# A change to a kernel

A Trainium2 kernel in raw Bass. Each change is traced through the code before it is run; then its result is given, and at the end why.

## The inputs

From the reference program:

~~~python
D_MODEL = 1024
BATCH = 1
SEQ = 2048
DEPTH = 1
N_MIXERS = 2
N_DIFF_LAYERS = (DEPTH + N_MIXERS - 1) // N_MIXERS
N_RET_LAYERS = DEPTH // N_MIXERS
DIFF_HEADS = 8
DIFF_HEAD_DIM = D_MODEL // DIFF_HEADS // 2
DIFF_V_DIM = 2 * DIFF_HEAD_DIM
Q_BLOCK = 128
NUM_BUCKETS = 32
MAX_EXACT = NUM_BUCKETS // 2
MAX_DISTANCE = 128
RET_HEADS = 4
RET_QK_DIM = D_MODEL
RET_HEAD_DK = RET_QK_DIM // RET_HEADS
RET_V_DIM = 2 * D_MODEL
RET_HEAD_DV = RET_V_DIM // RET_HEADS
RET_CHUNK = 128
RET_IN_DIM = 2 * RET_QK_DIM + 2 * RET_V_DIM
N_GROUPS = 4
EXPERTS_PER_GROUP = 8
N_EXPERTS = N_GROUPS * EXPERTS_PER_GROUP
TOP_K_INNER = 2
EXPERT_FF = D_MODEL // 2
ROW_BLOCK = 128
RMS_EPS = 1e-6
SUBLN_EPS = 1e-5
kernel_name = "hybrid_diffattn_retnet_hmoe"
_drawn_inputs = setup_inputs
def setup_inputs(seed: int = 0) -> dict:
    key = jax.random.key(seed)
    ks = jax.random.split(key, 20)
    def nrm(k, shape, scale):
        return jax.random.normal(k, shape, jnp.float32) * scale
    return {
        "x": nrm(ks[0], (BATCH, SEQ, D_MODEL), 1.0),
        "rel_bias_table": nrm(ks[1], (NUM_BUCKETS, DIFF_HEADS), 0.2),
        "norm_mix": 1.0 + nrm(ks[2], (DEPTH, D_MODEL), 0.01),
        "norm_ffn": 1.0 + nrm(ks[3], (DEPTH, D_MODEL), 0.01),
        "norm_final": 1.0 + nrm(ks[4], (D_MODEL,), 0.01),
        "diff_w_in": nrm(ks[5], (N_DIFF_LAYERS, D_MODEL, 3 * D_MODEL), D_MODEL ** -0.5),
        "diff_lambda_qk": nrm(ks[6], (N_DIFF_LAYERS, 4, DIFF_HEAD_DIM), 0.1),
        "diff_subln": 1.0 + nrm(ks[7], (N_DIFF_LAYERS, DIFF_V_DIM), 0.01),
        "diff_w_out": nrm(ks[8], (N_DIFF_LAYERS, D_MODEL, D_MODEL), D_MODEL ** -0.5),
        "ret_w_in": nrm(ks[9], (N_RET_LAYERS, D_MODEL, RET_IN_DIM), D_MODEL ** -0.5),
        "ret_w_out": nrm(ks[10], (N_RET_LAYERS, RET_V_DIM, D_MODEL), RET_V_DIM ** -0.5),
        "moe_w_group": nrm(ks[11], (DEPTH, D_MODEL, N_GROUPS), D_MODEL ** -0.5),
        "moe_b_group": nrm(ks[12], (DEPTH, N_GROUPS), 0.01),
        "moe_w_expert": nrm(ks[13], (DEPTH, D_MODEL, N_EXPERTS), D_MODEL ** -0.5),
        "moe_b_expert": nrm(ks[14], (DEPTH, N_EXPERTS), 0.01),
        "moe_w_gate": nrm(ks[15], (DEPTH, N_EXPERTS, D_MODEL, EXPERT_FF), D_MODEL ** -0.5),
        "moe_w_up": nrm(ks[16], (DEPTH, N_EXPERTS, D_MODEL, EXPERT_FF), D_MODEL ** -0.5),
        "moe_w_down": nrm(ks[17], (DEPTH, N_EXPERTS, EXPERT_FF, D_MODEL), EXPERT_FF ** -0.5),
    }
def setup_inputs(seed=0):
    import zlib
    import numpy as np
    out = dict(_drawn_inputs(seed))
    spreads = {}
    factors = {'norm_mix': 3.012,
     'norm_ffn': 3.744,
     'norm_final': 5.755,
     'diff_subln': 3.761,
     'moe_b_group': 7.57,
     'moe_b_expert': 4.816}
    for name, (base, spread) in spreads.items():
        noise = np.random.default_rng([zlib.crc32(name.encode()), seed]).standard_normal(out[name].shape)
        drawn = base * np.exp(spread * noise) if base else spread * noise
        out[name] = jnp.asarray(drawn.astype(out[name].dtype))
    for name, factor in factors.items():
        out[name] = (out[name] * factor).astype(out[name].dtype)
    return out
~~~

## The kernel

This version passes the check below. Parts that the changes do not touch are left out, as marked.

~~~python
from contextlib import ExitStack
import concourse.bass as bass
from concourse import mybir
F32 = mybir.dt.float32
F32R = mybir.dt.float32r
I32 = mybir.dt.int32
U32 = mybir.dt.uint32
ALU = mybir.AluOpType
ACT = mybir.ActivationFunctionType
AX = mybir.AxisListType
P = 128
SEQ = 2048
D = 1024
TILES = SEQ // P
KC = D // P
HEADS = 8
HALF = 64
NEG = -1e30
LOWEST = -3e38
LAMBDA_INIT = 0.8 - 0.6
POOL_NOT = 20
def gate(eng, sem, value, passed):
    eng.wait_ge(sem, value)
    eng.sem_inc(passed, 1)
FIRST_QUAD = 2
def load_q_quad(eng, scratch, place, h, j, landed):
    for hl in range(2):
        for lanes in (slice(0, HALF), slice(HALF, P)):
            eng.dma_start(place[lanes, hl].bitcast(F32),
                          scratch["qk"][h, hl, :, j * 512:(j + 1) * 512].rearrange("(m d) t -> d m t", m=2)
                          ).then_inc(landed, 16)
def project(nc, io, keep, scratch, sem):
    GROUPS = SEQ // 512
    WB = 256
# ... lines 35 to 124 stand in the diff
            with sp.Fori(0, VB - 1) as b:
                store_v(b, bass.ds(b * 2, 2))
            sp.wait_ge(filled, QK_FILLS + (VB - 1) * TILES + 1)
            load_q_quad(sp, scratch, keep["q_first"], 0, FIRST_QUAD, sem("b_q_in0"))
            sp.dma_start(keep["near_both"][:, 0, :], scratch["near"][0]).then_inc(k0_in, 16)
            store_v(VB - 1, slice(2 * (VB - 1), 2 * VB))
            for i in range(4):
# ... lines 132 to 324 stand in the diff
def attend(nc, io, keep, scratch, sem):
    SCALE = HALF ** -0.5
    NEAR = 2 * P
    WIDE = 1024
    QUADS = (FIRST_QUAD, 0, 3, 1)
    LEAD0, LEAD = 72, 104
    P0, P1 = 86 * 256, 24 * 256
    A_RING, V_LAG = 4, 2
    quads = [(h, j) for h in range(HEADS) for j in QUADS]
    rows = [(g, 4 * j + a) for g, (h, j) in enumerate(quads) for a in range(4)]
    pieces = []
    for r, (g, i) in enumerate(rows):
        w = (i + 1) * P
        for m in range(2):
            head = WIDE // 2 if w <= 3 * WIDE // 2 else WIDE
            for k0, n in [(0, w)] if w <= WIDE else [(0, head), (head, w - head)]:
                pieces.append((r, m, k0, n))
    units = [(g, k) for g, (h, j) in enumerate(quads) for k in range(4 * j + 4)]
    NG, NR, NC, NU = len(quads), len(rows), len(pieces), len(units)
    first_piece = [min(c for c in range(NC) if pieces[c][0] == r) for r in range(NR)]
# ... lines 345 to 363 left out
    slot_of = {c: n for n, cs in slots.items() for c in cs}
    def ring(capacity):
        at, live, offsets, frees, freed = 0, [], [], [], -1
        for r, (g, i) in enumerate(rows):
# ... lines 368 to 370 left out
            while any(o < at + w and at < o + n for _, o, n in live):
# ... lines 372 to 391 left out
    for n in range(BEGIN, END):
        if 0 <= n < NU:
            turn_of["T", n] = len(turns)
            turns.append(("T", n))
# ... lines 396 to 399 left out
    with ExitStack() as ctx:
        def sb(name, shape, dt=F32):
            return ctx.enter_context(nc.sbuf_tensor(name, shape, dt))
        k_st = (keep["k0"], sb("k_st", [P, 2, SEQ], F32R))
# ... lines 404 to 411 left out
        near = keep["near_both"]
# ... lines 413 to 423 left out
        ps_s = ctx.enter_context(nc.psum_tensor("ps_s", [P, 2, WIDE], F32))
        ps_t = ctx.enter_context(nc.psum_tensor("ps_t", [P, 2, 512], F32))
        ps_o = ctx.enter_context(nc.psum_tensor("ps_o", [P, 2, 512], F32))
        ident = keep["ident"]
# ... lines 428 to 430 left out
        inverted, coefed, scaled, mixed = s("inverted"), s("coefed"), s("scaled"), s("mixed")
        turned, t_out, summed = s("turned"), s("t_out"), s("summed")
# ... lines 433 to 440 left out
        passed = sem("passed")
# ... lines 442 to 446 left out
        def load_k(eng, h):
            for hl in range(2):
                eng.dma_start(k_st[h % 2][hl * HALF:(hl + 1) * HALF].bitcast(F32),
                              scratch["qk"][HEADS + h, hl].rearrange("(m d) t -> d m t", m=2)).then_inc(k_in[h % 2], 16)
# ... lines 451 to 458 left out
        def _(sp):
# ... lines 460 to 513 left out
        def _(pool):
            pool.memset(nil[:, :], 0.0).then_inc(nil_set, 1)
            for r in range(NR):
                pool.wait_ge(coefed, r + 1)
                for n, (c0, c1) in enumerate(parts(r)):
                    done = mixed_parts[r] + n + 1
# ... lines 520 to 557 left out
            def take(c):
                r, m, k0, n = pieces[c]
                g, i = rows[r]
                h = quads[g][0]
                last = k0 + n == (i + 1) * P
                n_near = min(n, NEAR) if last else 0
                far = n - n_near
                if c == first_piece[r]:
                    if r % 16 == 0:
                        dve.wait_ge(k_in[h % 2], 48 * (h // 2 + 1))
                    if p0_frees[r] >= 0:
                        dve.wait_ge(turned, turn_of["T", last_unit[rows[p0_frees[r]][0]]] + 1)
                    if p1_frees[r] >= 0:
                        dve.wait_ge(mixed, mixed_parts[p1_frees[r] + 1])
                p = (p0, p1)[m]
                dve.wait_ge(scored, c + 1)
                if far:
                    col = 0 if not last else 1
                    ins = nc.vector.tensor_scalar(p(r, k0, k0 + far), ps_s[:, c % 2, 0:far], SCALE, None,
                                                  ALU.mult, ALU.max, accum_out=top[:, r % 4, m, col:col + 1])
                if n_near:
                    ins = nc.vector.tensor_tensor_reduce(
                        p(r, k0 + far, k0 + n), ps_s[:, c % 2, far:n], near[:, h % 2, NEAR - n_near:NEAR],
                        SCALE, LOWEST, ALU.add, ALU.max, top[:, r % 4, m, 2:3])
                ins.then_inc(taken, 1)
# ... lines 583 to 702 left out
        def sb(name, shape, dt=F32):
            return ctx.enter_context(nc.sbuf_tensor(name, shape, dt))
# ... lines 705 to 730 left out
        own = sb("own", [P, 2, 2, EXPERTS])
        both = sb("both", [P, 2, EXPERTS])
        before = sb("before", [P, EXPERTS])
        rank = sb("rank", [P, 2, 2])
        junk = sb("junk", [P, 2, EXPERTS])
        slot_f, slot = sb("slot_f", [P, 2]), sb("slot", [P, 2, 2], I32)
# ... lines 737 to 753 left out
        ident, start = keep["ident"], sb("start", [P, EXPERTS])
# ... lines 755 to 758 left out
        x_in = [s("x_in0"), s("x_in1")]
        const_in, made, gain_in, gain_set, index_set = (
            s("const_in"), s("made"), s("gain_in"), s("gain_set"), s("index_set"))
        squared, summed, rooted, inverted, normed = (s(n) for n in ("squared", "summed", "rooted", "inverted", "normed"))
        turned, oT_hi_set, oT_lo_set, projected, x2_set = (s(n) for n in ("turned", "oT_hi", "oT_lo", "projected", "x2"))
# ... lines 764 to 772 left out
        passed = sem("passed")
        x_rows = io["x"].rearrange("o (t p) d -> (o t) p d", p=P)
        TURNED0, OT_LO0, PROJECTED0, X2_0, H2T0, ROUTED0, BOTH0, SLOT0, SUMMED0 = 2, 1, 2, 1, 1, 1, 1, 1, 1
# ... lines 776 to 1103 left out
def run_experts(nc, io, keep, scratch, sem, routing):
    with ExitStack() as ctx:
        def sb(name, shape, dt=F32):
            return ctx.enter_context(nc.sbuf_tensor(name, shape, dt, align_bytes=64))
# ... lines 1108 to 1115 left out
        table = sb("block_table", [1, P * COLS], I32)
# ... lines 1117 to 1119 left out
        xT_hi, xT_lo = sb("xT_hi", [P, D], F32R), sb("xT_lo", [P, D], F32R)
# ... lines 1121 to 1127 left out
        ps_y = ctx.enter_context(nc.psum_tensor("ps_y", [P, D], F32))
        ident = keep["ident"]
# ... lines 1130 to 1133 left out
        table_in, listed_in, x_in, x_turned = s("table_in"), s("listed_in"), s("x_in"), s("x_turned")
# ... lines 1135 to 1137 left out
        passed = sem("passed")
# ... lines 1139 to 1142 left out
        COL_EXPERT, COL_LIST, COL_NEXT, COL_FIRST, COL_BLOCKS, COL_HALF, COL_MOST = 0, 1, 2, 3, 4, 5, 7
# ... lines 1144 to 1225 left out
            def x_high(b):
                act.wait_ge(x_turned, b + (1 + X_TURNED0))
                nc.scalar.activation(xT_hi[:, :], ps_x[:, :], ACT.Copy).then_inc(x_hi_set, 1)
# ... lines 1229 to 1260 left out
        def _(dve):
# ... lines 1262 to 1280 left out
            def x_low(b):
                dve.wait_ge(x_hi_set, b + 1)
                nc.vector.tensor_tensor(xT_lo[:, :], ps_x[:, :], xT_hi[:, :].bitcast(F32), ALU.subtract).then_inc(x_lo_set, 1)
            def iteration(b, first):
                e = look(dve, b, COL_EXPERT, 0, EXPERTS - 1)
                more = look(dve, b, COL_NEXT, 0, 1)
                half = look(dve, b, COL_HALF, 0, 1)
# ... lines 1288 to 1305 left out
                nc.vector.tensor_tensor(hT_lo[:, :], ps_h[:, :], hT_hi[:, :].bitcast(F32), ALU.subtract).then_inc(h_lo_set, 1)
            for k in range(2):
                dve.wait_ge(sem(f"c_x2_out{k}"), 8 * TILES + 1)
                dve.wait_ge(sem(f"c_h2_out{k}"), 8 * TILES + 1)
# ... lines 1310 to 1317 left out
        def _(pe):
            route_tensor(pe)
            pe.sem_inc(x_turned, X_TURNED0)
            pe.sem_inc(y_taken, Y_TAKEN0)
            pe.sem_inc(d_used, D_USED0)
            def turn_x(b):
                pe.wait_ge(x_in, b * 16 + 16)
                for c in range(KC):
                    mm = pe.transpose(ps_x[:, c * P:(c + 1) * P], xg[:, c * P:(c + 1) * P], ident[:, :])
                mm.then_inc(x_turned, 1)
            def gate_up(b, ahead=None):
                pe.wait_ge(x_lo_set, b + 1)
                for c in range(KC):
# ... lines 1331 to 1334 left out
                    cs = slice(c * P, (c + 1) * P)
                    for k, (x, w) in enumerate(((xT_lo, gu_hi), (xT_hi, gu_lo), (xT_hi, gu_hi))):
                        for half in range(2):
                            mm = pe.matmul(ps_g[:, half, :], x[:, cs], w[:, c, half, :], start=c == 0 and k == 0,
                                           stop=c == KC - 1 and k == 2)
                    if c % GC == GC - 1:
                        mm.then_inc(gu_used, 1)
            def turn_h(b):
                pe.wait_ge(hid_set, b + 1)
                for f in range(FC):
                    mm = pe.transpose(ps_h[:, f * P:(f + 1) * P], hid[:, f * P:(f + 1) * P], ident[:, :])
                mm.then_inc(h_turned, 1)
            def down(k):
                pe.wait_ge(h_lo_set, k + H_LO0)
                pe.wait_ge(y_taken, k + (Y_TAKEN0 - 1))
                for f in range(FC):
                    if f % DC == 0:
                        pe.wait_ge(d_ready, k * DS + (f // DC + 1 + D_READY0 - DS))
                    fs = slice(f * P, (f + 1) * P)
                    for term, (h, w) in enumerate(((hT_lo, d_hi), (hT_hi, d_lo), (hT_hi, d_hi))):
                        for half in range(2):
                            hs = slice(half * 512, (half + 1) * 512)
                            mm = pe.matmul(ps_y[:, hs], h[:, fs], w[:, f, hs], start=f == 0 and term == 0,
                                           stop=f == FC - 1 and term == 2)
                    if f % DC == DC - 1:
                        mm.then_inc(d_used, 1)
# ... lines 1361 to 1365 left out
            with pe.Fori(1, n) as b:
# ... lines 1367 to 1370 left out
def finish(nc, io, keep, scratch, sem, out):
    with ExitStack() as ctx:
        def sb(name, shape, dt=F32):
            return ctx.enter_context(nc.sbuf_tensor(name, shape, dt))
        acc = sb("acc", [P, TILES, D])
        sq = sb("sq5", [P, D])
        g_row = sb("g5_row", [P, D])
        eps = sb("eps55", [P, 1])
        ss, rt, ri = sb("ss5", [P, TILES]), sb("rt5", [P, TILES]), sb("ri5", [P, TILES])
        s = lambda name: sem("e_" + name)
        g_in, eps_set = s("g_in"), s("eps")
        GROUPS = (0, 1, 2, 2, 3, 3, 3, 3, 4, 4, 4, 4, 5, 5, 5, 5)
        x_in = [s(f"x_in{k}") for k in range(6)]
        squared, rooted, inverted, done, stored = s("squared"), s("rooted"), s("inverted"), s("done"), s("stored")
        passed = sem("passed")
        block = ctx.enter_context(nc.Block())
        out_rows = out.rearrange("o (t p) d -> (o t) p d", p=P)
        x2_rows = scratch["x2"].rearrange("(t p) d -> t p d", p=P)
        @block.sync
        def _(sp):
            for t in range(TILES):
                sp.dma_start(acc[:, t, :], x2_rows[t]).then_inc(x_in[GROUPS[t]], 16)
                if t == 0:
                    sp.dma_start(g_row[:, :], io["norm_final"].rearrange("(o d) -> o d", o=1).to_broadcast([P, D])).then_inc(g_in, 16)
            for t in range(TILES):
                gate(sp, done, t + 1, passed)
                sp.dma_start(out_rows[t], acc[:, t, :]).then_inc(stored, 16)
            sp.wait_ge(stored, 16 * TILES)
        @block.gpsimd
        def _(pool):
            pool.memset(eps[:, :], 1e-6).then_inc(eps_set, 1)
        @block.scalar
        def _(act):
            act.wait_ge(eps_set, 1)
            for t in range(TILES):
                act.wait_ge(x_in[GROUPS[t]], 16 * GROUPS.count(GROUPS[t]))
                if t:
                    act.wait_ge(squared, t)
                nc.scalar.activation(sq[:, :], acc[:, t, :], ACT.Square, accum_out=ss[:, t:t + 1]).then_inc(squared, 1)
                act.wait_ge(squared, t + 1)
                nc.scalar.activation(rt[:, t:t + 1], ss[:, t:t + 1], ACT.Sqrt, bias=eps[:, 0:1], scale=1.0 / D).then_inc(rooted, 1)
        @block.vector
        def _(dve):
            dve.wait_ge(g_in, 16)
            for t in range(TILES):
                dve.wait_ge(rooted, t + 1)
                nc.vector.reciprocal(ri[:, t:t + 1], rt[:, t:t + 1]).then_inc(inverted, 1)
                dve.wait_ge(inverted, t + 1)
                nc.vector.scalar_tensor_tensor(out=acc[:, t, :], in0=acc[:, t, :], scalar=ri[:, t:t + 1], in1=g_row[:, :],
                                               op0=ALU.mult, op1=ALU.mult).then_inc(done, 1)
def build(nc, io, out):
    with ExitStack() as ctx:
        sems = {}
        def sem(name):
            if name not in sems:
                sems[name] = ctx.enter_context(nc.semaphore(name))
            return sems[name]
        def sb(name, shape, dt=F32):
            return ctx.enter_context(nc.sbuf_tensor(name, shape, dt))
        keep = {"ident": sb("ident", [P, P]), "ident_set": sem("ident_set")}
# ... lines 1431 to 1437 stand in the diff
            "h2": nc.dram_tensor("h2_rows", (SEQ + P, D), F32).ap(),
            "slots": nc.dram_tensor("slots", (SLOTS, 2), I32).ap(),
            "tab": nc.dram_tensor("tab", (P, COLS), I32).ap(),
        }
        ctx.enter_context(nc.sbuf_tensor("edge", [P, 24], F32, side="right"))
        p1 = ctx.enter_context(ExitStack())
        with nc.sbuf_tensor("w_raw", [P, KC, D // 4], F32, side="right") as w_raw:
            with nc.sbuf_tensor("stage", [P, 4, D], F32R, side="right") as stage:
                keep["w_raw"], keep["stage"] = w_raw, stage
        keep["p1_ring"] = p1.enter_context(nc.sbuf_tensor("p1_ring", [P, 24 * 256], F32, side="right"))
        with nc.sbuf_tensor("xt", [P, 4, D], F32, side="right") as xt:
            keep["xt"] = xt
        keep["o_t"] = keep["p1_ring"][:, 0:2 * D].rearrange("p (a d) -> p a d", a=2)
        wo_rest = keep["p1_ring"][:, 2 * D:(2 + KC // 2) * D].rearrange("p (c n) -> p c n", c=KC // 2)
        with nc.sbuf_tensor("wo_first", [P, KC // 2, D], F32, side="right") as wo_first:
            keep["wo_raw"] = (wo_first, wo_rest)
        k0 = ctx.enter_context(ExitStack())
        keep["k0"] = k0.enter_context(nc.sbuf_tensor("k0", [P, 2, SEQ], F32R, side="right"))
        with nc.sbuf_tensor("hn_place", [P, 2, KC, SEQ], F32):
            with nc.sbuf_tensor("q_first", [P, 2, 2, 512], F32R) as q_first:
                keep["q_first"] = q_first
                with nc.sbuf_tensor("w_place", [P, 2, D], F32):
                    with nc.sbuf_tensor("near_both", [P, 2, 2 * P], F32) as near_both:
                        keep["near_both"] = near_both
        project(nc, io, keep, scratch, sem)
        for name, shape in (("g2_row", [P, D]), ("w_r", [P, KC, ROUTES]), ("b_r", [P, ROUTES]), ("sub_g", [P, 1])):
            keep[name] = k0.enter_context(nc.sbuf_tensor(name, shape, F32, side="right"))
        attend(nc, io, keep, scratch, sem)
        with nc.sbuf_tensor("gu_raw", [P, 2, GS, GC, 2, FF], F32) as gu_raw:
            with nc.sbuf_tensor("gu_split_place", [P, 2, KC, 2, FF], F32):
                with nc.sbuf_tensor("d_raw", [P, DS, DC, D], F32) as d_raw:
                    keep["gu_raw"], keep["d_raw"] = gu_raw, d_raw
        with nc.sbuf_tensor("gu_first", [P, GS, GC, 2, FF], F32):
            routing = mix_and_route(nc, io, keep, scratch, sem)
        k0.close()
# ... lines 1473 to 1503 stand in the diff
~~~

## The check

Each version is built for the chip and then run in the instruction-level simulator with its race detector on. The run must end, and the outputs must be finite and agree with the reference within bounds. A version can fail by a data race, a semaphore race, a deadlock, NaN or inf, wrong values, a read of memory that it has not written, or a refusal by the build. The simulator fills memory that was never written with NaN and refuses most reads of bytes that still belong to an earlier tile.

## Change 1, to the kernel above

~~~diff
--- before.py
+++ after.py
@@ -35,90 +35,106 @@
     QKB = 2 * D // WB
     VB = D // WB
     BLOCKS = QKB + VB
+    PAIRS = KC // 2
     x_rows = io["x"].rearrange("o (t p) d -> (o t) p d", p=P)
-    w_rows = io["diff_w_in"].rearrange("o (c p) n -> p (o c) n", p=P)
+    w_blocks = io["w_in_blocks"]
     with ExitStack() as ctx:
         def sb(name, shape, dt=F32):
             return ctx.enter_context(nc.sbuf_tensor(name, shape, dt))
-        hnT_hi = sb("hnT_hi", [P, KC, SEQ], F32R)
-        hnT_lo = sb("hnT_lo", [P, KC, SEQ], F32R)
+        xT_hi = sb("xT_hi_all", [P, KC, SEQ], F32R)
+        with nc.sbuf_tensor("xT_raw", [P, KC, SEQ], F32) as xT_raw:
+            pass
+        xT_lo = sb("xT_lo_all", [P, KC, SEQ], F32R)
         w_raw, stage = keep["w_raw"], keep["stage"]
         w_hi = sb("w_hi", [P, 2, KC, WB], F32R)
         w_lo = sb("w_lo", [P, 2, KC, WB], F32R)
-        g_row = sb("g_row", [P, D])
-        xt, k0 = keep["xt"], keep["k0"]
-        skewed = xt[:, 0:2, :].rearrange("p a d -> p (a d)")
-        unskewed = xt[:, 2:4, :].rearrange("p a d -> p (a d)")
-        onehot, z = sb("onehot", [32, 2 * P]), sb("z", [HEADS, 3 * P])
-        table, z0, flip = sb("table", [32, HEADS]), sb("z0", [HEADS, 1]), sb("flip", [P, P])
-        sumsq = sb("sumsq", [P, 2, 4])
-        root = sb("root", [P, 2, 4])
-        rstd = sb("rstd", [P, 2, 4])
+        xt = keep["xt"]
+        near = xt[:, 0:2, :].rearrange("p a d -> p (a d)")
+        rows_scale = xt[:, 2:4, :].rearrange("p a d -> p (a d)")
+        scaled_out = sb("scaled_out", [P, 2, 512])
+        g_col, far_bias = sb("g_col", [P, KC]), sb("far_bias", [P, HEADS])
+        sumsq, root, rstd = sb("sumsq", [P, TILES]), sb("root", [P, TILES]), sb("rstd", [P, TILES])
         eps, warm = sb("eps", [P, 1]), sb("warm", [P, 1])
-        junk = hnT_lo[:, :, (TILES - 1) * P:]
         ps = ctx.enter_context(nc.psum_tensor("ps1", [P, 8, 512], F32))
         ident = keep["ident"]
         s = lambda name: sem("a_" + name)
+        xT_in = [s(f"xT_in{g}") for g in range(GROUPS)]
         x_in = [s(f"x_in{i}") for i in range(4)]
+        w0_in = [s("w0_in0"), s("w0_in1")]
         g_in, eps_set, w_in, w_split = s("g_in"), s("eps_set"), s("w_in"), s("w_split")
-        squared, rooted, inverted, normed = s("squared"), s("rooted"), s("inverted"), s("normed")
-        turned, hn_hi, hn_lo = s("turned"), s("hn_hi"), s("hn_lo")
-        filled, out_hi, out_lo, w_hi_set = s("filled"), s("out_hi"), s("out_lo"), s("w_hi_set")
+        squared, rooted, inverted = s("squared"), s("rooted"), s("inverted")
+        scale_out, scale_in = s("scale_out"), s("scale_in")
+        x_hi, x_lo = s("x_hi"), s("x_lo")
+        filled, scaled, out_hi, out_lo, w_hi_set = s("filled"), s("scaled"), s("out_hi"), s("out_lo"), s("w_hi_set")
         stored = [s(f"stored{i}") for i in range(4)]
-        tab_in, z_set, moved, flipped, flip_set = s("tab_in"), s("z_set"), s("moved"), s("flipped"), s("flip_set")
+        near_in, near_set, near_out = s("near_in"), s("near_set"), s("near_out")
         k0_in = sem("b_k_in0")
         passed = sem("passed")
         ident_set = keep["ident_set"]
         block = ctx.enter_context(nc.Block())
         BANKS = 8
-        AHEAD = (3, 5, 7, 8)
-        TURNED0, HN_LO0, NORMED0, INVERTED0, SQUARED0 = 4, 2, 1, 1, 1
         QK_FILLS = QKB * BANKS
         V_FILLS = VB * TILES
-        def x_tile(g, i):
-            return (xt if g % 2 == 0 else stage.bitcast(F32))[:, i, :]
-        def turned_tile(t):
-            return ps[:, (t % 2) * 2:(t % 2) * 2 + 2, :].rearrange("p a (b t) -> p (a b) t", t=P)
-        def roots(g):
-            return 4 + g
-        def ahead(t):
-            return AHEAD[t] if t < len(AHEAD) else AHEAD[-1] + t - len(AHEAD) + 1
+        def group(g):
+            return slice(g * 512, (g + 1) * 512)
+        def pair(j):
+            return slice(2 * j, 2 * j + 2)
+        def x_row(t):
+            return stage.bitcast(F32)[:, t, :] if t < 4 else xt[:, t % 2, :]
+        def x_row_in(t):
+            return (x_in[t % 4], 16) if t < 4 else (x_in[t % 2], 16 * (t // 2))
         @block.sync
         def _(sp):
-            sp.dma_start(table[:, :], io["rel_bias_table"]).then_inc(tab_in, 16)
-            sp.dma_start(onehot[:, :], io["bucket_of_distance"][:, 0:2 * P]).then_inc(tab_in, 16)
-            sp.dma_start(g_row[:, :], io["norm_mix"].to_broadcast([P, D])).then_inc(g_in, 16)
-            for g in range(GROUPS):
-                if g == 2:
-                    sp.wait_ge(z_set, 3)
-                    sp.dma_start(scratch["z"], z[:, :]).then_inc(moved, 16)
-                for i in range(4):
-                    if g >= 2:
-                        sp.wait_ge(turned, (g - 2) * 4 + i + 1 + TURNED0)
-                    sp.dma_start(x_tile(g, i), x_rows[g * 4 + i]).then_inc(x_in[g % 2 * 2 + i // 2], 16)
-            sp.wait_ge(turned, 12 + TURNED0)
-            sp.wait_ge(moved, 16)
-            zt = scratch["z"]
-            sp.dma_start(skewed.rearrange("p (h c) -> p h c", h=HEADS),
-                         bass.AP(tensor=zt.tensor, offset=0, ap=[[1, P], [3 * P, HEADS], [1, 2 * P]])).then_inc(tab_in, 16)
-            sp.wait_ge(z_set, 7)
-            sp.dma_start(scratch["near"].rearrange("h p c -> p h c"),
-                         unskewed.rearrange("p (h c) -> p h c", h=HEADS)).then_inc(moved, 16)
-            with sp.Fori(0, QKB) as b:
+            def load_xT(g, first, last):
+                sp.dma_start(xT_raw[:, first:last, group(g)], io["x_by_group"][g, :, first:last, :]).then_inc(xT_in[g], 16)
+            def load_w0(half):
+                cs = slice(half * KC // 2, (half + 1) * KC // 2)
+                sp.dma_start(w_raw[:, cs, :], w_blocks[0, :, cs, :]).then_inc(w0_in[half], 16)
+            sp.dma_start(g_col[:, :], io["norm_mix_cols"]).then_inc(g_in, 16)
+            load_w0(0)
+            load_xT(0, 0, 2)
+            load_w0(1)
+            for j in range(1, PAIRS):
+                load_xT(0, 2 * j, 2 * j + 2)
+            for g in range(1, GROUPS):
+                load_xT(g, 0, KC // 2)
+                load_xT(g, KC // 2, KC)
+            sp.dma_start(far_bias[:, :], io["far_bias"]).then_inc(near_in, 16)
+            def spread(g):
+                gate(sp, inverted, g + 1, passed)
+                sp.dma_start(scratch["rstd"][g * 4:(g + 1) * 4].rearrange("t p -> p t"), rstd[:, g * 4:(g + 1) * 4],
+                             allow_slow_non_contiguous=True).then_inc(scale_out, 16)
+                gate(sp, scale_out, 16 * (g + 1), passed)
+                sp.dma_start(rows_scale[:, group(g)],
+                             scratch["rstd"][g * 4:(g + 1) * 4].rearrange("(o t) p -> o (t p)", o=1).to_broadcast([P, 512])
+                             ).then_inc(scale_in, 16)
+            def store(dst, n):
+                sp.dma_start(dst[:, :, (n // 2) * 512:(n // 2) * 512 + 512],
+                             stage[:, n % 4, :].bitcast(F32).rearrange("p (h t) -> p h t", h=2)).then_inc(stored[n % 4], 16)
+            def store_first(n):
+                sp.wait_ge(out_lo, n + 1)
+                store(scratch["qk"][n % 2].rearrange("h p t -> p h t"), n)
+            spread(0)
+            spread(1)
+            for g in range(2, GROUPS):
+                store_first(2 * g - 4)
+                store_first(2 * g - 3)
+                spread(g)
+            for n in range(4, 8):
+                store_first(n)
+            with sp.Fori(1, QKB) as b:
                 for n in range(8):
-                    sp.wait_ge(out_lo, b * 8 + (BANKS + n + 1))
-                    dst = scratch["qk"][bass.ds(b * 2 + n % 2, 1)].rearrange("o h p t -> p (o h) t")
-                    sp.dma_start(dst[:, :, (n // 2) * 512:(n // 2) * 512 + 512],
-                                 stage[:, n % 4, :].bitcast(F32).rearrange("p (h t) -> p h t", h=2)).then_inc(stored[n % 4], 16)
+                    sp.wait_ge(out_lo, b * 8 + (n + 1))
+                    store(scratch["qk"][bass.ds(b * 2 + n % 2, 1)].rearrange("o h p t -> p (o h) t"), n)
             for i in range(4):
                 sp.wait_ge(stored[i], 16 * QK_FILLS // 4 + 1)
-            sp.wait_ge(moved, 32)
+            sp.wait_ge(near_out, 16)
             for hl in range(2):
-                sp.dma_start(k0[hl * HALF:(hl + 1) * HALF].bitcast(F32),
+                sp.dma_start(keep["k0"][hl * HALF:(hl + 1) * HALF].bitcast(F32),
                              scratch["qk"][HEADS, hl].rearrange("(m d) t -> d m t", m=2)).then_inc(k0_in, 16)
             def store_v(b, first):
                 for n in range(TILES):
-                    sp.wait_ge(out_lo, b * TILES + (BANKS + QK_FILLS + n + 1))
+                    sp.wait_ge(out_lo, b * TILES + (QK_FILLS + n + 1))
                     dst = scratch["v"][first, n].rearrange("h p e -> p h e")
                     sp.dma_start(dst, stage[:, n % 4, 0:WB].bitcast(F32).rearrange("p (h e) -> p h e", h=2)
                                  ).then_inc(stored[n % 4], 16)
@@ -132,193 +148,214 @@
                 sp.wait_ge(stored[i], 16 * (QK_FILLS + V_FILLS) // 4 + 1)
         @block.gpsimd
         def _(pool):
+            pool.memset(eps[:, :], 1e-6).then_inc(eps_set, 1)
             pool.memset(ident[:, :], 1.0).then_inc(ident_set, 1)
             pool.wait_ge(ident_set, 1)
             pool.affine_select(out=ident[:, :], in_=ident[:, :], compare_op=ALU.is_equal, fill=0.0, base=0,
                                pattern=[[-1, P]], channel_multiplier=1).then_inc(ident_set, 1)
-            pool.memset(eps[:, :], 1e-6).then_inc(eps_set, 1)
-            pool.memset(flip[:, :], 1.0).then_inc(flip_set, 1)
-            pool.wait_ge(flip_set, 1)
-            pool.affine_select(out=flip[:, :], in_=flip[:, :], compare_op=ALU.is_equal, fill=0.0, base=-(P - 1),
-                               pattern=[[1, P]], channel_multiplier=1).then_inc(flip_set, 1)
-            with pool.Fori(0, BLOCKS) as b:
+            def load_w(b, at):
                 gate(pool, w_split, b + 1, passed)
-                pool.dma_start(w_raw[:, :, :], w_rows[:, :, bass.ds(b * WB, WB)]).then_inc(w_in, 16)
+                pool.dma_start(w_raw[:, :, :], w_blocks[at].rearrange("o p c n -> p (o c) n")).then_inc(w_in, 16)
+            load_w(1, slice(1, 2))
+            load_w(2, slice(2, 3))
+            pool.wait_ge(squared, TILES)
+            pool.dma_start(near, io["near_bias"]).then_inc(near_in, 16)
+            pool.wait_ge(near_set, HEADS)
+            pool.dma_start(scratch["near"].rearrange("h p c -> p h c"),
+                           near.rearrange("p (h c) -> p h c", h=HEADS)).then_inc(near_out, 16)
+            with pool.Fori(3, BLOCKS) as b:
+                load_w(b, bass.ds(b, 1))
         @block.scalar
         def _(act):
-            act.sem_inc(squared, 1)
             act.wait_ge(eps_set, 1)
-            def measure(t):
-                g, i = t // 4, t % 4
-                act.wait_ge(x_in[g % 2 * 2 + i // 2], g // 2 * 32 + 32)
-                act.wait_ge(squared, t + SQUARED0)
-                nc.scalar.activation(junk, x_tile(g, i).rearrange("p (c e) -> p c e", c=KC), ACT.Square,
-                                     accum_out=sumsq[:, g % 2, i:i + 1]).then_inc(squared, 1)
-                if g == 0 or i == 3:
-                    own = slice(i, i + 1) if g == 0 else slice(0, 4)
-                    act.wait_ge(squared, t + 1 + SQUARED0)
-                    if g >= 2:
-                        act.wait_ge(inverted, roots(g - 2) + INVERTED0)
-                    nc.scalar.activation(root[:, g % 2, own], sumsq[:, g % 2, own], ACT.Sqrt, bias=eps[:, 0:1],
-                                         scale=1.0 / D).then_inc(rooted, 1)
             nc.scalar.activation(warm[:, :], eps[:, :], ACT.Sqrt, bias=eps[:, 0:1], scale=1.0)
-            for t in range(AHEAD[0]):
-                measure(t)
-            for t in range(TILES):
-                act.wait_ge(turned, t + 1 + TURNED0)
-                nc.scalar.activation(hnT_hi[:, :, t * P:(t + 1) * P], turned_tile(t), ACT.Copy).then_inc(hn_hi, 1)
-                for u in range(ahead(t), min(ahead(t + 1), TILES)):
-                    measure(u)
-            def take(fill, n, slot_uses, dst, src):
-                act.wait_ge(filled, fill + 1)
+            def load_row(t):
+                act.dma_start(x_row(t), x_rows[t]).then_inc(x_row_in(t)[0], 16)
+            def x_high(g, j):
+                if g == 0:
+                    act.wait_ge(xT_in[0], 16 * (j + 1))
+                else:
+                    act.wait_ge(xT_in[g], 16 * (j // 2 + 1))
+                nc.scalar.activation(xT_hi[:, pair(j), group(g)], xT_raw[:, pair(j), group(g)], ACT.Copy).then_inc(x_hi, 1)
+            def w0_high(half):
+                act.wait_ge(w0_in[half], 16)
+                for c in range(half * KC // 2, (half + 1) * KC // 2):
+                    ins = nc.scalar.activation(w_hi[:, 0, c, :], w_raw[:, c, :], ACT.Copy, scale=g_col[:, c:c + 1])
+                ins.then_inc(w_hi_set, 1)
+            def measure(g):
+                for t in range(4 * g, 4 * g + 4):
+                    act.wait_ge(*x_row_in(t))
+                    nc.scalar.activation(x_row(t), x_row(t), ACT.Square, accum_out=sumsq[:, t:t + 1]).then_inc(squared, 1)
+                    if 4 <= t < TILES - 2:
+                        act.wait_ge(squared, t + 1)
+                        load_row(t + 2)
+                act.wait_ge(squared, 4 * g + 4)
+                nc.scalar.activation(root[:, 4 * g:4 * g + 4], sumsq[:, 4 * g:4 * g + 4], ACT.Sqrt, bias=eps[:, 0:1],
+                                     scale=1.0 / D).then_inc(rooted, 1)
+            def take(fill, n, slot_uses):
+                act.wait_ge(scaled, fill)
                 act.wait_ge(stored[n % 4], slot_uses + 1)
-                nc.scalar.activation(dst, src, ACT.Copy).then_inc(out_hi, 1)
-            with act.Fori(0, QKB) as b:
+                nc.scalar.activation(stage[:, n % 4, 0:512], scaled_out[:, n % 2, :], ACT.Copy).then_inc(out_hi, 1)
+            act.wait_ge(g_in, 16)
+            w0_high(0)
+            x_high(0, 0)
+            w0_high(1)
+            for j in range(1, PAIRS):
+                x_high(0, j)
+            for j in range(PAIRS):
+                x_high(1, j)
+            for t in range(6):
+                load_row(t)
+            for j in range(PAIRS):
+                x_high(2, j)
+            measure(0)
+            for j in range(PAIRS):
+                x_high(3, j)
+            measure(1)
+            for n in range(2):
+                take(n + 1, n, 0)
+            measure(2)
+            for n in range(2, 4):
+                take(n + 1, n, 0)
+            measure(3)
+            for n in range(4, 8):
+                take(n + 1, n, 16)
+            with act.Fori(1, QKB) as b:
                 for n in range(8):
-                    take(b * 8 + n + 1, n, b * 32 + 16 * (n // 4), stage[:, n % 4, 0:512], ps[:, (n + 4) % 8, :])
-            act.wait_ge(out_lo, BANKS + QK_FILLS)
+                    take(b * 8 + n + 1, n, b * 32 + 16 * (n // 4))
             with act.Fori(0, VB) as b:
                 for n in range(TILES):
                     act.wait_ge(filled, b * TILES + (QK_FILLS + n + 2))
                     act.wait_ge(stored[n % 4], b * 64 + (QKB * 32 + 16 * (n // 4) + 1))
-                    nc.scalar.activation(stage[:, n % 4, 0:WB].bitcast(F32), ps[:, (n + 4) % 8, 0:WB], ACT.Copy).then_inc(out_lo, 1)
+                    nc.scalar.activation(stage[:, n % 4, 0:WB].bitcast(F32), ps[:, n % 8, 0:WB], ACT.Copy,
+                                         scale=rstd[:, n:n + 1]).then_inc(out_lo, 1)
         @block.vector
         def _(dve):
-            dve.sem_inc(out_lo, BANKS)
-            dve.sem_inc(hn_lo, 2)
-            for one in [w_split, inverted, normed, *stored]:
+            for one in [w_split, *stored]:
                 dve.sem_inc(one, 1)
-            dve.wait_ge(flipped, 1)
-            nc.vector.tensor_copy(z0[:, :], ps[0:HEADS, 5, 0:1]).then_inc(z_set, 1)
-            dve.wait_ge(z_set, 1)
-            nc.vector.tensor_scalar(z[:, 0:2 * P], ps[0:HEADS, 5, 0:2 * P], z0[:, 0:1], HALF ** 0.5,
-                                    ALU.subtract, ALU.mult).then_inc(z_set, 1)
-            dve.wait_ge(z_set, 2)
-            nc.vector.memset(z[:, 2 * P:3 * P], NEG).then_inc(z_set, 1)
-            dve.wait_ge(g_in, 16)
-            def scale(t):
-                g, i = t // 4, t % 4
-                if g == 0 or i == 0:
-                    own, done = (slice(i, i + 1), i + 1) if g == 0 else (slice(0, 4), roots(g))
-                    dve.wait_ge(rooted, done)
-                    if g >= 2:
-                        dve.wait_ge(normed, (g - 1) * 4 + NORMED0)
-                    nc.vector.reciprocal(rstd[:, g % 2, own], root[:, g % 2, own]).then_inc(inverted, 1)
-                    dve.wait_ge(inverted, done + INVERTED0)
-                nc.vector.scalar_tensor_tensor(out=x_tile(g, i), in0=x_tile(g, i), scalar=rstd[:, g % 2, i:i + 1],
-                                               in1=g_row[:, :], op0=ALU.mult, op1=ALU.mult).then_inc(normed, 1)
+            def x_low(g, j):
+                dve.wait_ge(x_hi, g * PAIRS + j + 1)
+                nc.vector.tensor_tensor(xT_lo[:, pair(j), group(g)], xT_raw[:, pair(j), group(g)],
+                                        xT_hi[:, pair(j), group(g)].bitcast(F32), ALU.subtract).then_inc(x_lo, 1)
+            def w_low(slot, c):
+                return nc.vector.scalar_tensor_tensor(out=w_lo[:, slot, c, :], in0=w_raw[:, c, :], scalar=g_col[:, c:c + 1],
+                                                      in1=w_hi[:, slot, c, :].bitcast(F32), op0=ALU.mult, op1=ALU.subtract)
             def split(b, slot, freed=None):
-                dve.wait_ge(w_in, b * 16 + 16)
+                dve.wait_ge(w_in, b * 16)
                 if freed is not None:
                     dve.wait_ge(filled, freed + 1)
-                nc.vector.tensor_copy(w_hi[:, slot], w_raw[:, :, :]).then_inc(w_hi_set, 1)
-                dve.wait_ge(w_hi_set, b + 1)
-                nc.vector.tensor_tensor(w_lo[:, slot], w_raw[:, :, :], w_hi[:, slot].bitcast(F32),
-                                        ALU.subtract).then_inc(w_split, 1)
-            def take(fill, dst, hi, src):
+                for c in range(KC):
+                    ins = nc.vector.tensor_scalar(w_hi[:, slot, c, :], w_raw[:, c, :], g_col[:, c:c + 1], None, ALU.mult)
+                ins.then_inc(w_hi_set, 1)
+                dve.wait_ge(w_hi_set, b + 2)
+                for c in range(KC):
+                    ins = w_low(slot, c)
+                ins.then_inc(w_split, 1)
+            def invert(g):
+                dve.wait_ge(rooted, g + 1)
+                nc.vector.reciprocal(rstd[:, 4 * g:4 * g + 4], root[:, 4 * g:4 * g + 4]).then_inc(inverted, 1)
+            def scale(fill, n):
+                dve.wait_ge(filled, fill + 1)
+                dve.wait_ge(scale_in, 16 * (n // 2 + 1))
+                nc.vector.tensor_tensor(scaled_out[:, n % 2, :], ps[:, n % 8, :], rows_scale[:, group(n // 2)],
+                                        ALU.mult).then_inc(scaled, 1)
+            def low(fill, n):
                 dve.wait_ge(out_hi, fill)
-                nc.vector.tensor_tensor(dst, src, hi.bitcast(F32), ALU.subtract).then_inc(out_lo, 1)
-            def take_block(b, first):
+                nc.vector.tensor_tensor(stage[:, n % 4, 512:1024], scaled_out[:, n % 2, :],
+                                        stage[:, n % 4, 0:512].bitcast(F32), ALU.subtract).then_inc(out_lo, 1)
+                dve.wait_ge(out_lo, fill)
+            def take_block(first):
                 for n in range(8):
-                    take(first + n + 1, stage[:, n % 4, 512:1024], stage[:, n % 4, 0:512], ps[:, (n + 4) % 8, :])
-            scale(0)
-            scale(1)
-            for t in range(TILES):
-                dve.wait_ge(hn_hi, t + 1)
-                if t >= TILES - 1:
-                    dve.wait_ge(squared, TILES + SQUARED0)
-                nc.vector.tensor_tensor(hnT_lo[:, :, t * P:(t + 1) * P], turned_tile(t),
-                                        hnT_hi[:, :, t * P:(t + 1) * P].bitcast(F32), ALU.subtract).then_inc(hn_lo, 1)
-                if t + 2 < TILES:
-                    scale(t + 2)
-                if t == 1:
-                    split(0, 0)
-            for k in range(4):
-                if k == 2:
-                    split(1, 1, 0)
-                dve.wait_ge(flipped, 2 + k // 2)
-                nc.vector.tensor_copy(unskewed[:, k * 512:(k + 1) * 512], ps[:, 2 + k % 2, :]).then_inc(z_set, 1)
-            take_block(0, 0)
+                    scale(first + n + 1, n)
+                    low(first + n + 1, n)
+            dve.wait_ge(g_in, 16)
+            for half in range(2):
+                dve.wait_ge(w_hi_set, half + 1)
+                for c in range(half * KC // 2, (half + 1) * KC // 2):
+                    ins = w_low(0, c)
+            ins.then_inc(w_split, 1)
+            for g in range(3):
+                for j in range(PAIRS):
+                    x_low(g, j)
+            split(1, 1)
+            for j in range(PAIRS):
+                x_low(3, j)
+            invert(0)
+            for g in range(GROUPS):
+                scale(2 * g + 1, 2 * g)
+                scale(2 * g + 2, 2 * g + 1)
+                if g + 1 < GROUPS:
+                    invert(g + 1)
+                if g == GROUPS - 1:
+                    dve.wait_ge(near_in, 32)
+                    for h in range(HEADS):
+                        nc.vector.tensor_scalar(near[:, h * 2 * P:(h + 1) * 2 * P], near[:, h * 2 * P:(h + 1) * 2 * P],
+                                                far_bias[:, h:h + 1], HALF ** 0.5, ALU.subtract, ALU.mult).then_inc(near_set, 1)
+                low(2 * g + 1, 2 * g)
+                low(2 * g + 2, 2 * g + 1)
             split(2, 0, 8)
-            take_block(1, 8)
+            take_block(8)
             with dve.Fori(1, QKB // 2) as b2:
                 for half in range(2):
                     split(b2 * 2 + half + 1, 1 - half, b2 * 16 + half * 8)
-                    take_block(b2 * 2 + half, b2 * 16 + half * 8)
+                    take_block(b2 * 16 + half * 8)
             for b in range(VB):
                 if b + 1 < VB:
                     split(QKB + b + 1, (b + 1) % 2, QK_FILLS + b * TILES)
         @block.tensor
         def _(pe):
-            pe.wait_ge(ident_set, 2)
-            pe.sem_inc(turned, 4)
             pe.sem_inc(filled, 1)
-            pe.wait_ge(tab_in, 32)
-            pe.matmul(ps[0:HEADS, 5, 0:2 * P], table[:, :], onehot[:, :], start=True, stop=True).then_inc(flipped, 1)
-            TERMS = ((w_lo, hnT_hi), (w_hi, hnT_lo), (w_hi, hnT_hi))
-            def term(half, n, k):
-                w, h = TERMS[k]
-                for c in range(KC):
-                    mm = pe.matmul(ps[:, (n + 4) % 8, :], w[:, half, c, (n % 2) * P:(n % 2 + 1) * P],
-                                   h[:, c, (n // 2) * 512:(n // 2 + 1) * 512], start=k == 0 and c == 0,
-                                   stop=k == 2 and c == KC - 1)
-                if k == 2:
+            TERMS = ((w_hi, xT_hi), (w_lo, xT_hi), (w_hi, xT_lo))
+            def product(half, n, k, c):
+                w, x = TERMS[k]
+                mm = pe.matmul(ps[:, n % 8, :], w[:, half, c, (n % 2) * P:(n % 2 + 1) * P], x[:, c, group(n // 2)],
+                               start=k == 0 and c == 0, stop=k == 2 and c == KC - 1)
+                if k == 2 and c == KC - 1:
                     mm.then_inc(filled, 1)
-            def first_term(n, k):
-                if n == 0 and k == 0:
-                    pe.wait_ge(w_split, 2)
-                    pe.wait_ge(z_set, 2)
-                if n % 2 == 0 and k == 0:
-                    pe.wait_ge(hn_hi, n // 2 * 4 + 4)
-                if n % 2 == 0 and k == 1:
-                    pe.wait_ge(hn_lo, n // 2 * 4 + 4 + HN_LO0)
-                term(0, n, k)
-            for t in range(TILES):
-                pe.wait_ge(normed, t + 1 + NORMED0)
-                if t >= 2:
-                    pe.wait_ge(hn_lo, t - 1 + HN_LO0)
-                for c in range(KC):
-                    mm = pe.transpose(ps[:, (t % 2) * 2 + c // 4, (c % 4) * P:(c % 4 + 1) * P],
-                                      x_tile(t // 4, t % 4)[:, c * P:(c + 1) * P], ident[:, :])
-                mm.then_inc(turned, 1)
-                if t >= 4:
-                    first_term((t - 4) // 3, (t - 4) % 3)
-            pe.wait_ge(hn_lo, TILES + HN_LO0)
-            pe.wait_ge(tab_in, 48)
-            pe.wait_ge(flip_set, 2)
-            for n in range(4, 8):
-                if n < 6:
-                    pe.wait_ge(z_set, 3 + 2 * (n - 4))
-                    for k in range(2):
-                        q = 2 * (n - 4) + k
-                        mm = pe.matmul(ps[:, 2 + k, :], flip[:, :], skewed[:, q * 512:(q + 1) * 512], start=True, stop=True)
-                    mm.then_inc(flipped, 1)
-                if n == 6:
-                    pe.wait_ge(z_set, 7)
+            for g in range(GROUPS):
                 for k in range(3):
-                    first_term(n, k)
+                    for n in (2 * g, 2 * g + 1):
+                        for c in range(KC):
+                            if n % 2 == 0 and c % 2 == 0 and k != 1:
+                                pe.wait_ge((x_hi, None, x_lo)[k], g * PAIRS + c // 2 + 1)
+                            if n == 0 and k == 0 and c % (KC // 2) == 0:
+                                pe.wait_ge(w_hi_set, c // (KC // 2) + 1)
+                            if n == 0 and k == 1 and c == 0:
+                                pe.wait_ge(w_split, 2)
+                            product(0, n, k, c)
             def block_of(b, half, first):
                 pe.wait_ge(w_split, b + 2)
                 for n in range(8):
-                    pe.wait_ge(out_lo, first + n + 1)
+                    pe.wait_ge(scaled, first + n - 7)
                     for k in range(3):
-                        term(half, n, k)
+                        for c in range(KC):
+                            product(half, n, k, c)
             block_of(1, 1, 8)
             with pe.Fori(1, QKB // 2) as b2:
                 for half in range(2):
                     block_of(b2 * 2 + half, half, b2 * 16 + half * 8)
-            with pe.Fori(0, VB // 2) as b2:
+            def block_of_v(b, half, bank_free):
+                pe.wait_ge(w_split, b + (QKB + 2))
+                for n in range(TILES):
+                    bank_free(n)
+                    k = 0
+                    for w, x in TERMS:
+                        for c in range(KC):
+                            mm = pe.matmul(ps[:, n % 8, 0:WB], x[:, c, n * P:(n + 1) * P], w[:, half, c, :],
+                                           start=k == 0, stop=k == 23)
+                            k += 1
+                    mm.then_inc(filled, 1)
+            def free_of_first(n):
+                if n < 8:
+                    pe.wait_ge(scaled, QK_FILLS - 7 + n)
+                else:
+                    pe.wait_ge(out_lo, QK_FILLS + n - 7)
+            block_of_v(0, 0, free_of_first)
+            block_of_v(1, 1, lambda n: pe.wait_ge(out_lo, QK_FILLS + TILES + n - 7))
+            with pe.Fori(1, VB // 2) as b2:
                 for half in range(2):
-                    pe.wait_ge(w_split, b2 * 2 + (QKB + half + 2))
-                    for n in range(TILES):
-                        pe.wait_ge(out_lo, b2 * (2 * TILES) + (QK_FILLS + half * TILES + n + 1))
-                        k = 0
-                        for w, h in TERMS:
-                            for c in range(KC):
-                                mm = pe.matmul(ps[:, (n + 4) % 8, 0:WB], h[:, c, n * P:(n + 1) * P], w[:, half, c, :],
-                                               start=k == 0, stop=k == 23)
-                                k += 1
-                        mm.then_inc(filled, 1)
+                    block_of_v(b2 * 2 + half, half,
+                               lambda n, half=half: pe.wait_ge(out_lo, b2 * (2 * TILES) + (QK_FILLS + half * TILES + n - 7)))
 EXPERTS = 32
 GROUPS_E = 4
 ROUTES = GROUPS_E + EXPERTS
@@ -1431,7 +1468,7 @@
         scratch = {
             "qk": nc.dram_tensor("qk", (2 * HEADS, 2, P, SEQ), F32).ap(),
             "v": nc.dram_tensor("v", (HEADS, TILES, P, P), F32).ap(),
-            "z": nc.dram_tensor("z_rows", (HEADS, 3 * P), F32).ap(),
+            "rstd": nc.dram_tensor("rstd_rows", (TILES, P), F32).ap(),
             "near": nc.dram_tensor("near_rows", (HEADS, P, 2 * P), F32).ap(),
             "o": nc.dram_tensor("o_rows", (SEQ, D), F32).ap(),
             "x2": nc.dram_tensor("x2_rows", (SEQ + P, D), F32).ap(),
@@ -1473,31 +1510,43 @@
         p1.close()
         run_experts(nc, io, keep, scratch, sem, routing)
         finish(nc, io, keep, scratch, sem, out)
-_INS = ["x", "rel_bias_table", "norm_mix", "norm_ffn", "norm_final", "diff_w_in", "diff_lambda_qk", "diff_subln",
+_INS = ["x", "norm_ffn", "norm_final", "diff_lambda_qk", "diff_subln",
         "diff_w_out", "moe_w_group", "moe_b_group", "moe_w_expert", "moe_b_expert", "moe_w_gate", "moe_w_up",
         "moe_w_down"]
-def distance_buckets(buckets=32, most=128):
+def near_biases(table, most=128):
     import math
     import numpy as np
-    distance = np.maximum(2 * P - 1 - np.arange(3 * P), 0)
+    buckets = table.shape[0]
+    rel = P + np.arange(P)[:, None] - np.arange(2 * P)[None, :]
+    distance = np.maximum(rel, 0)
     exact = buckets // 2
     f = np.maximum(distance, exact).astype(np.float32)
     far = exact + (np.log(f / exact) / math.log(most / exact) * (buckets - exact)).astype(np.int32)
     bucket = np.where(distance < exact, distance, np.minimum(far, buckets - 1))
-    return (np.arange(buckets)[:, None] == bucket[None, :]).astype(np.float32)
+    near = np.where(rel[:, None, :] >= 0, table[bucket].transpose(0, 2, 1), np.float32(NEG))
+    return near.reshape(P, -1).astype(np.float32)
+def laid_out(inputs):
+    import numpy as np
+    x = np.asarray(inputs["x"]).reshape(SEQ, D)
+    w = np.asarray(inputs["diff_w_in"]).reshape(KC, P, 12, 256)
+    table = np.asarray(inputs["rel_bias_table"])
+    return {
+        "x_by_group": x.reshape(4, 512, KC, P).transpose(0, 3, 2, 1),
+        "w_in_blocks": w.transpose(2, 1, 0, 3),
+        "norm_mix_cols": np.asarray(inputs["norm_mix"]).reshape(KC, P).T,
+        "near_bias": near_biases(table),
+        "far_bias": np.broadcast_to(table[-1], (P, HEADS)),
+    }
 def kernel(**inputs):
     import numpy as np
     import concourse.bacc as bacc
     from concourse.bass_utils import run_bass_kernel_spmd as run
     nc = bacc.Bacc("TRN2", target_bir_lowering=False, num_devices=1)
     arrays, io = {}, {}
-    for name in _INS:
-        a = np.ascontiguousarray(inputs[name])
+    for name, value in [(name, inputs[name]) for name in _INS] + list(laid_out(inputs).items()):
+        a = np.ascontiguousarray(value)
         arrays["in_" + name] = a
         io[name] = nc.dram_tensor("in_" + name, a.shape, mybir.dt.from_np(a.dtype), kind="ExternalInput").ap()
-    a = distance_buckets()
-    arrays["in_bucket_of_distance"] = a
-    io["bucket_of_distance"] = nc.dram_tensor("in_bucket_of_distance", a.shape, F32, kind="ExternalInput").ap()
     out = nc.dram_tensor("out", (1, SEQ, D), F32, kind="ExternalOutput").ap()
     build(nc, io, out)
     return run(nc, [arrays], core_ids=[0]).results[0]["out"]
~~~

### Trace

1. The hunks, in order.
   - `project` setup: `xT_raw` shares its address with `xT_lo`. `scaled_out`, `g_col`, `far_bias`, `rows_scale` and `near` are new. New semaphores are `xT_in[4]`, `w0_in[2]`, `x_hi`, `x_lo`, `scale_in`, `scale_out`, `scaled`, `near_*`. The offset of 8 on `out_lo` goes.
   - sync: loads transposed x, spreads `rstd` through DRAM, stores q/k from `stage`.
   - gpsimd: loads w blocks from 1, and loads and stores `near`.
   - scalar: `x_high`, `w0_high`, `load_row`, `measure`, `take`, then the V copies scaled by `rstd`. The line `act.wait_ge(out_lo, BANKS + QK_FILLS)` is removed.
   - vector: `x_low`, `split`, `scale`, `low`.
   - tensor: no transposes; banks are `n % 8`.
   - `build` and `kernel`: scratch `rstd`, inputs laid out on the host.

2. Space. Does the left side grow? The two 64 KiB arrays and the two 16 KiB w arrays keep their sizes. `scaled_out` adds 4 KiB; `g_row` (4 KiB), `onehot` (1 KiB), `z` (1.5 KiB) and `flip` (0.5 KiB) go. It shrinks. The 8 KiB `q_first` place still matches `w_hi` slot 0, since `w_hi` still follows two 64 KiB arrays.

3. `xT_raw` and `xT_lo` at one address. `x_low` reads raw and writes the same elements at the same offsets, after `dve.wait_ge(x_hi, g * PAIRS + j + 1)`, so the scalar read of raw is done. Pair j of group g is touched by no other pair. Closed. x without gain times w with gain, then times rstd per token, equals the old product; V multiplies rows by `rstd[:, n:n + 1]`, where partition is token. Closed.

4. Weights of block 0. `w0_high` halves raise `w_hi_set` to 1 and 2, and DVE forms `w_lo` after each. `w_split` starts at 1 and reaches 2, which frees `load_w(1)`. `split(1, 1)` waits `w_in` 16, raises `w_hi_set` to 3 and waits 1 + 2 = 3. `split(2, 0, 8)` waits `filled` 9 = 1 + 8 fills. The counts agree.

5. The rstd cycle. `spread(0)` needs `inverted` 1; `scale(1, 0)` needs `scale_in` 16. `invert(1)` comes after `scale(2, 1)`, and its `rooted` 2 comes from `measure(1)`, before the first `take`. `invert(2)` follows fills 3 and 4, and `measure(2)` follows takes of fills 1 and 2. `spread(2)` first waits for `out_lo` 2, which DVE gives in g = 0. `invert(3)` needs `measure(3)`, after takes 3 and 4. No cycle. Two `scale_in` DMAs are not in flight together at a deciding wait, because `invert(1)` follows the wait for 16.

6. x transfers. `load_xT(0, ...)` issues four DMAs on `xT_in[0]`, all with nothing between their completions and their successors' issue. The scalar engine waits `xT_in[0]` at 16, 32, 48, 64. Can 16 be reached without the first DMA landed? The Trainium skill's DMA page says each of up to 16 engines posts its own increment, and that with two DMAs in flight on one semaphore a wait for the first's count can pass through the second's early increments. Completion is not FIFO per issuing engine. So `x_high(0, 0)` can pass on increments of pairs 1 to 3. Nothing closes this. Groups 1 to 3 have the same form with two DMAs each, waits at 16 and 32.

7. Row loads. `for t in range(6): load_row(t)` puts rows 0 and 4 both on `x_in[0]`, and rows 1 and 5 on `x_in[1]`. `measure(0)` waits for `(x_in[0], 16)` with both issued. The same ambiguity arises. For t = 4 the wait is 32, the full sum; row 6 is issued only after `squared` 5. Only rows 0 and 1 are ambiguous.

8. PSUM banks. Block 1, n = 0 waits `scaled` 8 + 0 - 7 = 1, the read of bank 0. Last QK block, n = 7: first = 56, wait 56, the previous fill of bank 7. V block 0, n = 0 waits `scaled` 57, n = 8 waits `out_lo` 65. V block 1, n = 0 waits `out_lo` 73 = 64 + 9, fill n = 8 of V block 0, the same bank. All are the right reader counts, provided `out_lo` counts in order.

9. Does `out_lo` count in order? DVE raises it in `low` 64 times. The scalar engine raises it in V. The old wait on `out_lo` between them is gone. At V n = 0, ACT waits `filled` 66 and `stored[0]` at 0 + (256 + 0 + 1) = 257. The 256 on `stored[0]` end with the store of n = 4 in the last QK block. `filled` 66 needs PE's `scaled` 57 and `w_split` 10, both from before `low` of fills 62 to 64. ACT itself has only finished `out_hi` 64, which is what starts DVE's `low(64, 7)`.
   So ACT's V increment and DVE's increment for fill 64 are unordered. The count 64 can be met by DVE's 63 plus ACT's one, and both the SP wait `b * 8 + (n + 1)` = 64 and `dve.wait_ge(out_lo, fill)` at 64 can be met by either. SP would then store `stage[:, 3]` while its low half is still being written. V n = 1 and 2 wait only for `stored[1]` and `stored[2]`, so they do not close it.

10. Places of `stage` and `xt`. `take(1, 0)` writes `stage[:, 0]` after `measure(0)` and its `squared` wait. `near` is loaded into `xt[:, 0:2]` after `squared` 16. `k0` overwrites `xt` after all four `stored` counts and `near_out` 16, and all reads of `rows_scale` precede those stores. Closed.

11. Weighing. Space, banks, aliasing and the rstd cycle close. Two kinds of semaphore fault found in the steps above stay open: partial counts on `xT_in[g]` and `x_in[0]`/`x_in[1]` with several DMAs in flight, met first and present in every schedule that issues them together; and `out_lo` raised by two unordered engines where the old wait was removed. Both are waits that different increments can meet. A data race report on `xT_raw` or `stage` is the near alternative. The forecast is a semaphore race.

Verdict before the run: it fails with a semaphore race (chance of passing: 8 in 100).

### Result

The version failed with a semaphore race.

~~~text
SemaphoreRace: Activation (I-414) waits for semaphore $101 a_xT_in0 >= 16, which can be met by SP (I-54) (incremented it to 16) and also by SP (I-58) (incremented it to 64): on hardware the wait may pass after either.
~~~

## Why change 1 failed

Another version passed the same check. Against the failing version (the hunks that bear on the fault; 4 others are left out):

~~~diff
--- before.py
+++ after.py
@@ -58,8 +58,8 @@
         ps = ctx.enter_context(nc.psum_tensor("ps1", [P, 8, 512], F32))
         ident = keep["ident"]
         s = lambda name: sem("a_" + name)
-        xT_in = [s(f"xT_in{g}") for g in range(GROUPS)]
-        x_in = [s(f"x_in{i}") for i in range(4)]
+        xT_in = [[s(f"xT_in{g}_{k}") for k in range(4 if g == 0 else 2)] for g in range(GROUPS)]
+        x_in = [s(f"x_in{i}") for i in range(3)]
         w0_in = [s("w0_in0"), s("w0_in1")]
         g_in, eps_set, w_in, w_split = s("g_in"), s("eps_set"), s("w_in"), s("w_split")
         squared, rooted, inverted = s("squared"), s("rooted"), s("inverted")
@@ -82,15 +82,17 @@
         def x_row(t):
             return stage.bitcast(F32)[:, t, :] if t < 4 else xt[:, t % 2, :]
         def x_row_in(t):
-            return (x_in[t % 4], 16) if t < 4 else (x_in[t % 2], 16 * (t // 2))
+            return (x_in[2], 64) if t < 4 else (x_in[t % 2], 16 * (t // 2 - 1))
         @block.sync
         def _(sp):
             def load_xT(g, first, last):
-                sp.dma_start(xT_raw[:, first:last, group(g)], io["x_by_group"][g, :, first:last, :]).then_inc(xT_in[g], 16)
+                sp.dma_start(xT_raw[:, first:last, group(g)], io["x_by_group"][g, :, first:last, :]).then_inc(
+                    xT_in[g][first // (last - first)], 16)
             def load_w0(half):
                 cs = slice(half * KC // 2, (half + 1) * KC // 2)
                 sp.dma_start(w_raw[:, cs, :], w_blocks[0, :, cs, :]).then_inc(w0_in[half], 16)
             sp.dma_start(g_col[:, :], io["norm_mix_cols"]).then_inc(g_in, 16)
+            sp.dma_start(far_bias[:, :], io["far_bias"]).then_inc(g_in, 16)
             load_w0(0)
             load_xT(0, 0, 2)
             load_w0(1)
@@ -172,10 +173,7 @@
             def load_row(t):
                 act.dma_start(x_row(t), x_rows[t]).then_inc(x_row_in(t)[0], 16)
             def x_high(g, j):
-                if g == 0:
-                    act.wait_ge(xT_in[0], 16 * (j + 1))
-                else:
-                    act.wait_ge(xT_in[g], 16 * (j // 2 + 1))
+                act.wait_ge(xT_in[g][j if g == 0 else j // 2], 16)
                 nc.scalar.activation(xT_hi[:, pair(j), group(g)], xT_raw[:, pair(j), group(g)], ACT.Copy).then_inc(x_hi, 1)
             def w0_high(half):
                 act.wait_ge(w0_in[half], 16)
@@ -223,6 +221,7 @@
             with act.Fori(1, QKB) as b:
                 for n in range(8):
                     take(b * 8 + n + 1, n, b * 32 + 16 * (n // 4))
+            act.wait_ge(out_lo, QK_FILLS)
             with act.Fori(0, VB) as b:
                 for n in range(TILES):
                     act.wait_ge(filled, b * TILES + (QK_FILLS + n + 2))
~~~

The message names `a_xT_in0 >= 16`. On the sync queue, `load_xT(0, 0, 2)` and the three loads of `for j in range(1, PAIRS)` all end in `.then_inc(xT_in[g], 16)` on one semaphore, with no wait between them. Issued in order they bring the count to 16, 32, 48 and 64; the message gives 16 for I-54 and 64 for I-58. `x_high(0, 0)` waits for 16 and then reads chunks 0 and 1 of `xT_raw`. A later load can supply that 16, or part of it.

The message says that the wait may pass after either load. The Trainium skill's DMA page gives the reason: each engine's last descriptor adds 1, only the full count means all data landed, completion is not FIFO per issuing engine, and each slot in flight needs its own semaphore.

The repair indexes `xT_in[g][first // (last - first)]`, one semaphore per load, and `x_high` waits 16 on its own. Each of these waits can then be met by its own load alone. For rows it puts 0 to 3 on `x_in[2]` with the full sum of 64, and rows from 4 on use `x_in[t % 2]`, where row 4 waits 16.

The result on a chip could be wrong: the page records stale partitions from two DMAs sharing a semaphore, and the activation could round stale bytes into `xT_hi`. Not run.

The trace in hindsight. The forecast was right. Step 6 decided it: four loads on one semaphore, waited for at 16, 32, 48 and 64.

The result settles only step 6's group 0 doubt. Groups 1 to 3 (two loads each), step 7's rows 0 and 4, and 1 and 5, and step 9 were never reached by the message. The passing version changes all three: separate semaphores, `x_in[2]` with 64, and `act.wait_ge(out_lo, QK_FILLS)` before the V copies. Step 9's count holds: `take` of fill 64 needs `scaled` 64, which follows `out_lo` 63, so of the vector engine's increments only its last, for fill 64, was open.

To carry over. When a change issues several DMAs back to back on one semaphore, check that every wait asks for the full sum of all those that can be in flight; a wait for a partial sum needs its own semaphore, unless each increment it leaves out is ordered after the wait or after the increments it counted. When a change removes a wait between two engines' increments of one semaphore, check what still orders them.
